# A change to a kernel

A Trainium2 kernel in raw Bass. Each change is traced through the code before it is run; then its result is given, and at the end why.

## The inputs

From the reference program:

~~~python
D_MODEL = 2048
BATCH = 1
SEQ = 256
DEPTH = 1
GLA_HEADS = 4
GLA_KEY_DIM = D_MODEL // 2
GLA_VALUE_DIM = D_MODEL
GLA_HEAD_K = GLA_KEY_DIM // GLA_HEADS
GLA_HEAD_V = GLA_VALUE_DIM // GLA_HEADS
GK_RANK = 16
GATE_LOGIT_NORMALIZER = 16.0
CHUNK = 64
CONV_WIDTH = D_MODEL
CONV_K = 3
FFN_HIDDEN = ((8 * D_MODEL + 3 * 256 - 1) // (3 * 256)) * 256
EPS = 1e-6
IN_SPLITS = [
    GLA_KEY_DIM,
    GLA_KEY_DIM,
    GLA_VALUE_DIM,
    GLA_VALUE_DIM,
    GK_RANK,
    CONV_WIDTH,
    CONV_WIDTH,
    CONV_WIDTH,
    D_MODEL,
    D_MODEL,
]
IN_COLS = int(sum(IN_SPLITS))
SPLIT_IDX = [int(i) for i in np.cumsum(IN_SPLITS)[:-1]]
HYENA_WIDTH = 1024
CONV_WIDTH_2 = 3
FILTER_EMB_DIM = 33
FILTER_HIDDEN = 64
DECAY_TARGET = 1e-2
FAST_DECAY_PCT = 0.3
SLOW_DECAY_PCT = 1.5
DECAY_SHIFT = 0.05
N_HEADS = 8
QK_NOPE_DIM = 128
QK_ROPE_DIM = 64
V_HEAD_DIM = 128
Q_LORA_RANK = 512
KV_LORA_RANK = 256
ROPE_THETA = 10000.0
Q_BLOCK = 128
ATTN_WIDTH = N_HEADS * V_HEAD_DIM
def setup_inputs(seed=0):
    out = dict(first_inputs(seed))
    for name, value in second_inputs(seed + 1).items():
        if name != "x":
            out[name + "_2"] = value
    return out
def setup_inputs(seed=0):
    import zlib
    import numpy as np
    out = dict(_drawn_inputs(seed))
    spreads = {}
    factors = {'b_gk_up': 2.764,
     'gla_norm_w': 5.776,
     'ffn_norm_w': 2.753,
     'hyena_conv_b_2': 2.846,
     'filt_b1_2': 3.19,
     'filt_b2_2': 2.746,
     'ffn_conv_b_2': 4.978}
    for name, (base, spread) in spreads.items():
        noise = np.random.default_rng([zlib.crc32(name.encode()), seed]).standard_normal(out[name].shape)
        drawn = base * np.exp(spread * noise) if base else spread * noise
        out[name] = __import__('jax').numpy.asarray(drawn.astype(out[name].dtype))
    for name, factor in factors.items():
        out[name] = (out[name] * factor).astype(out[name].dtype)
    return out
~~~

## The kernel

This version passes the check below. Parts that the changes do not touch are left out, as marked.

~~~python
from contextlib import ExitStack, contextmanager
import numpy as np
import concourse.bass as bass
from concourse import mybir
F32 = mybir.dt.float32
F32R = mybir.dt.float32r
ALU = mybir.AluOpType
ACT = mybir.ActivationFunctionType
AX = mybir.AxisListType
P = 128
D = 2048
S = 256
# ... lines 13 to 17 left out
GT = FT // GROUPS
# ... lines 19 to 44 left out
FORMS = 14
PASSES = COLS // 2
FF_UNITS = 2 * GT + PASSES * FORMS
# ... lines 48 to 54 left out
FF_TILES = 2 * GT + 2 * COLS
class Steps:
    def __init__(self, engine, sem):
        self.engine, self.sem, self.n, self.run = engine, sem, 0, 0
# ... lines 59 to 65 left out
    def loop(self, count, per, start=0):
# ... lines 67 to 70 left out
        self.n, self.run = first + count * per, 0
def k_blocks(u, run=0):
    if isinstance(run, int):
# ... lines 74 to 87 left out
NH = 8
ROPE = 64
QK_SCALE = (P + ROPE) ** -0.5
EMB, FILT = 33, 64
U_LAT = U_FF1 + GROUPS * FF_UNITS
U_HY = U_LAT + QT + KVT + 1
N_HY = 4
U_UQ = U_HY + N_HY
U_UK = U_UQ + 3
U_UV = U_UK + 2
U_HY2 = U_UV + 2
U_WO2 = U_HY2 + 3 * HT - N_HY
U_FF2 = U_WO2 + DT
# ... lines 101 to 125 stand in the diff
    def take(slot):
        count[slot] += 1
        return slot, count[slot]
    u = 0
    while u < N_UNITS:
        if any(s <= u < s + GROUPS * FF_UNITS and (u - s) % FF_UNITS >= 2 * GT for s in (U_FF1, U_FF2)):
            for n, (place, _) in enumerate(PIECES):
                pieces[u, n] = take(order[place])
            for form, n in PIECE_OF.items():
                units[u + form] = pieces[u, n]
            order = [order[n] for n in NEXT_SLOTS]
            u += FORMS
# ... lines 138 to 155 left out
def build_program(nc, d, out):
    ctx = ExitStack()
    with ctx:
# ... lines 159 to 312 left out
        lo_made = sem("lo_made")
        hi_used = sem("hi_used")
        lo_used = sem("lo_used")
# ... lines 316 to 445 left out
        snapped = sem("snapped")
# ... lines 447 to 458 left out
        PASS_STARTS = [s + g * FF_UNITS + 2 * GT + p * FORMS for s in (U_FF1, U_FF2) for g in range(GROUPS) for p in range(PASSES)]
        def sums_before(u):
            return 4 * PASS_STARTS.index(u)
        SUM_OF = {M_5: 1, M_6: 2, M_7: 3, M_4: 4}
        WEIGHT_SUMS = {s + form: sums_before(s) + n for s in PASS_STARTS for form, n in SUM_OF.items()}
        def next_unit(u, run):
            return isinstance(run, int) and U_FF2 <= u + run < U_FF2 + 2
# ... lines 466 to 469 left out
        def made(u, run):
            if next_unit(u, run):
                return u + run
            return U_FF2 + 2 if isinstance(run, int) and u + run == U_FF2 - 1 else run + (u + 1)
        def splits(u, run):
            return 2 if isinstance(run, int) and u + run == U_FF2 + 1 else 1
        def consumed(u, run):
            if isinstance(run, int) and U_FF2 <= u + run < U_FF2 + 4:
# ... lines 478 to 481 left out
        def _(sp):
# ... lines 483 to 488 left out
                sp.dma_start(raw[:, slot, 0:width], src[index][:, 0:width]).then_inc(raw_loaded[slot], 16)
            def load(u0, src, n, width):
                with sp.Fori(0, n // 4) as i:
                    for j in range(4):
                        unit(u0 + j, 4 * i, src, 4 * i + j, width)
            def down_loads(u, src):
                for n in range(len(PIECES)):
                    slot = PIECE_RAW[u, n][0]
                    if n < 4:
# ... lines 498 to 504 stand in the diff
            sp.dma_start(h[:, 0:2], d["x"][:, 0:2]).then_inc(x_loaded[0], 16)
            sp.dma_start(h[:, 2:4], d["x"][:, 2:4]).then_inc(x_second, 16)
            sp.sem_inc(raw_loaded[0], 16)
            for g in range(4):
                part_ = slice(512 * g, 512 * (g + 1))
                sp.dma_start(raw[:, 1, part_], d["w_in"][0][:, part_]).then_inc(raw_loaded[1] if g == 3 else first_loaded[g], 16)
                if g < 3:
                    load_x(g + 1)
            unit(2, 0, d["w_in"], 1, 2048)
# ... lines 514 to 527 left out
            for g in range(GROUPS):
# ... lines 529 to 532 left out
                for p in range(PASSES):
                    down_loads(U_FF1 + g * FF_UNITS + 2 * GT + p * FORMS, d["w_down"][g, p])
# ... lines 535 to 545 left out
            sp.wait_ge(lo_used, U_HY2)
# ... lines 547 to 574 left out
            for g in range(GROUPS):
                u0 = U_FF2 + g * FF2_UNITS
                if g:
                    load(u0, d["w_up"][g], 2 * GT, 2048)
                for p in range(PASSES):
                    down_loads(u0 + 2 * GT + p * FORMS, d["w_down_2"][g, p])
                    if g and p == 0:
                        sp.wait_ge(lo_used, u0 + 2 * GT)
# ... lines 583 to 587 left out
            for half in range(2):
                cols = slice(256 * half, 256 * (half + 1))
                sp.wait_ge(fin_made, 2 * COLS + half)
                sp.dma_start(out[1, :, D - 512 + 256 * half:D - 256 + 256 * half], h_tok[:, COLS - 1, 1, cols]).then_inc(out_stored, 16)
            sp.wait_ge(out_stored, 16 * (2 * COLS + 1))
        @block.scalar
        def _(act):
            step = Steps(act, act_step)
            def settle():
                act.sem_inc(act_settled, 1)
            def split(u, run=0):
                if k_blocks(u, run) is None:
                    return
                kt = k_blocks(u, run)
                if u in WEIGHT_SUMS:
                    act.wait_ge(w_summed, WEIGHT_SUMS[u])
                else:
                    act.wait_ge(raw_loaded[UNIT_RAW[u][0]], raw_count(u, run))
                if u > SPLIT:
                    act.wait_ge(hi_used, consumed(u, run))
                    if not next_unit(u, run):
                        act.wait_ge(lo_made, made(u - SPLIT, run))
                act.activation(hi_part(u, run)[:, 0:kt * P], raw_of(u)[:, 0:kt * P], ACT.Copy).then_inc(hi_made, splits(u, run))
            def mixed(t, run, done, n=1):
                b = bank(t)
                act.wait_ge(lo_used, done)
# ... lines 614 to 671 left out
            with act.Fori(0, HEADS // 2) as i:
                for g in range(2):
# ... lines 674 to 676 left out
                    act.wait_ge(lo_used, 8 * i + (U_V + 4 * g + 4))
# ... lines 678 to 712 left out
            def output_gates(hd):
                u, t = U_OUT + 8 * hd, T_OUT + 4 * hd
                for n, into in ((0, g_tok), (1, m_tok)):
# ... lines 716 to 719 left out
                    act.wait_ge(lo_used, u + 4 * n + 4)
# ... lines 721 to 739 left out
            for n in range(COLS):
# ... lines 741 to 748 left out
                if n == 1:
                    act.wait_ge(lo_used, U_WO + 4)
# ... lines 751 to 759 left out
            for g in range(GROUPS):
                u0, t0 = U_FF1 + g * FF_UNITS, T_FF1 + g * FF_TILES
                v0, g0 = 3 * DT + g * GT, DT + 2 + g * GT
                def gated(run, pairs, ahead=0):
                    for p in range(2):
                        u, t = u0 + 2 * p, t0 + 2 * p
# ... lines 766 to 775 left out
                if g == 0:
# ... lines 777 to 779 left out
                    split(u0 + 2)
# ... lines 781 to 788 left out
                u1, t1 = u0 + 2 * GT, t0 + 2 * GT
                def v_square(n):
                    for c in range(2):
                        act.wait_ge(h_added, 4 * COLS + 2 * n + c + 1)
                        if n or c:
                            act.wait_ge(x_squared if n and c == 0 else v_squared, 2 * n + c)
                        act.activation(squares[:], h_tok[:, n, c], ACT.Square, scale=D ** -0.5,
                                       accum_out=s_v[:, c, n:n + 1]).then_inc(v_squared, 1)
                def x_square(n):
                    for c in range(2):
                        act.wait_ge(h_read, 2 * n + c + 1)
                        act.wait_ge(v_squared if c == 0 else x_squared, 2 * n + (2 if c == 0 else 1))
                        act.activation(squares[:], h_tok[:, n, c], ACT.Square, scale=D ** -0.5,
                                       accum_out=s_x[:, c, n:n + 1]).then_inc(x_squared, 1)
                def both_high(n):
                    tokens_high(n, DT, lambda m: both_gain[:, m:m + 1])
# ... lines 805 to 820 stand in the diff
                        act.wait_ge(lo_used, u1 + FORMS)
                        act.sem_inc(small_made, 2 * COLS)
            def root_of(made_, number, into, mean, done):
                act.wait_ge(made_, number)
                act.activation(into, mean, ACT.Sqrt, bias=column("eps", 0)).then_inc(done, 1)
            v_square(3)
            tokens_high(COLS - 1, DT, lambda m: both_gain[:, m:m + 1])
            x_square(3)
            split(U_LAT + 2)
            root_of(v_mean, 1, r_h[:], r_h[:], v_root)
# ... lines 831 to 843 left out
            def mixer_part(s):
# ... lines 845 to 847 left out
                if s == 2:
                    for n, (a, b) in enumerate(LATENTS):
# ... lines 850 to 902 left out
            for n in range(3 * HT):
                u, t, _ = hyena_unit(n)
# ... lines 905 to 909 left out
                if n == N_HY - 1:
# ... lines 911 to 919 left out
                    for u in range(U_UV, U_HY2):
# ... lines 921 to 924 left out
                        act.wait_ge(lo_used, u + 1)
# ... lines 926 to 932 left out
            def attn_branch(q):
                t = T_WO2 + 2 * q
                act.wait_ge(lo_used, U_WO2 + 2 * q + 2)
# ... lines 936 to 1006 left out
            for g in range(GROUPS):
                u0, t0 = U_FF2 + g * FF2_UNITS, T_FF2 + g * FF2_TILES
                v0, g0 = V_FF2 + g * GT, G_FF2 + g * GT
                def gated(run, pairs, ahead=1, last=False):
                    for p in range(2):
                        u, t = u0 + 2 * p, t0 + 2 * p
# ... lines 1013 to 1026 left out
                else:
                    split(u0 + 2)
# ... lines 1029 to 1033 left out
                u1, t1 = u0 + 2 * GT, t0 + 2 * GT
# ... lines 1035 to 1042 left out
                def first_out(u, t, form, done, c, k):
                    act.wait_ge(lo_used, u + done + 1)
                    act.activation(ff_out[:, c, k], acc[:, bank(t + form)], ACT.Copy).then_inc(snapped, 1)
                for p in range(PASSES):
                    u, t = u1 + FORMS * p, t1 + 4 * p
                    for form in range(FORMS):
                        split(u + form + 2)
                        if g == 0 and form == M_5:
                            first_out(u, t, 3, M_1, 2 * p, 0)
                            first_out(u, t, 2, M_5, 2 * p + 1, 1)
                        if g == 0 and form == M_6:
                            first_out(u, t, 3, M_6, 2 * p + 1, 0)
                        if g == 0 and form == M_7:
                            first_out(u, t, 3, M_7, 2 * p, 1)
# ... lines 1057 to 1063 stand in the diff
                            out_square(2 * p, 0)
                            out_square(2 * p, 1)
                if g:
                    for k in range(2):
                        out_square(COLS - 1, k)
                        root_of(out_mean, k + 1, r_out[:, k:k + 1], r_out[:, k:k + 1], out_root)
        @block.gpsimd
        def _(pool):
            pool.memset(w_gk[:], 0.0).then_inc(gk_cleared, 1)
            pool.memset(gkl[:], 0.0).then_inc(gk_cleared, 1)
            pool.wait_ge(folded, 3)
            pool.wait_ge(lat_squared, QT)
            pool.tensor_tensor(mix_sq[:, 0:2], mix_sq[:, 0:2], mix_sq[:, 2:4], ALU.add).then_inc(folded, 1)
            pool.wait_ge(folded, 4)
            pool.tensor_tensor(mix_sq[:, 0], mix_sq[:, 0], mix_sq[:, 1], ALU.add).then_inc(folded, 1)
        @block.vector
        def _(dve):
            step = Steps(dve, dve_step)
            def split(u, run=0):
                if k_blocks(u, run) is None:
                    return
                kt = k_blocks(u, run)
                dve.wait_ge(hi_made, made(u, run))
                if u > SPLIT:
                    dve.wait_ge(lo_used, consumed(u, run))
                dve.tensor_tensor(lo_part(u, run)[:, 0:kt * P], raw_of(u)[:, 0:kt * P],
                                  hi_part(u, run)[:, 0:kt * P], ALU.subtract).then_inc(lo_made, splits(u, run))
            def total(t, run, n=1):
                b = bank(t)
                if step.n:
                    step.wait()
                dve.wait_ge(small_made, run + (t + n))
                if n == 1:
                    dve.tensor_tensor(tmp[:, b % 2], acc[:, b, 0:S], small[:, b % 2], ALU.add).then_inc(acc_free, 1)
# ... lines 1098 to 1313 left out
            def weight_sum(u, n):
                if n == 1:
                    dve.wait_ge(x_sums_lo, 3 * (sums_before(u) // 8 + 1))
                    piece_loaded(u, B_11)
                    piece_loaded(u, B_12)
                    out_, a, b = w_sum[:], piece(u, B_12), piece(u, B_11)
                if n == 2:
                    dve.wait_ge(lo_made, u + M_5 + 1)
                    piece_loaded(u, B_22)
                    out_, a, b = w_sum[:], piece(u, B_22), w_sum[:]
                if n == 3:
                    out_, a, b = piece(u, B_12), piece(u, B_22), piece(u, B_12)
                if n == 4:
                    dve.wait_ge(lo_made, u + M_2 + 1)
                    dve.wait_ge(w_summed, sums_before(u) + 2)
                    out_, a, b = piece(u, B_21), piece(u, B_21), w_sum[:]
                dve.tensor_tensor(out_, a, b, ALU.subtract).then_inc(w_summed, 1)
            def hidden_sums(n, ready):
# ... lines 1332 to 1335 left out
                for m, (out_, a, b, op) in enumerate(((x_22, x_21, x_22, ALU.add), (x_21, x_11, x_21, ALU.subtract),
# ... lines 1337 to 1339 left out
            def hidden_low(n):
                for m, (out_, x, high_) in enumerate(((s_14_lo[:], x_sums[:, 4:8], s_14_hi[:]),
# ... lines 1342 to 1345 left out
            def snap(u, bnk, form, out_):
                dve.wait_ge(lo_used, u + form + 1)
                dve.tensor_tensor(out_, out_, acc[:, bnk], ALU.add).then_inc(snapped, 1)
            dve.wait_ge(x_tok_loaded, 16)
            for n in range(COLS):
                for m in range(4):
                    if m == 3:
                        dve.wait_ge(lo_used, U_WO + 4 * n + 4)
# ... lines 1354 to 1366 left out
            step(dve.reciprocal(r_w[:], r_w[:]))
            step.wait()
            for c in range(2):
                dve.tensor_scalar(diag[:, c], ident[:], r_w[:, c:c + 1], None, ALU.mult).then_inc(diag_made, 1)
            tokens_low(COLS - 1, 0, 2 * DT, ffn_gain)
            for g in range(GROUPS):
                u0, t0 = U_FF1 + g * FF_UNITS, T_FF1 + g * FF_TILES
                v0, g0 = 3 * DT + g * GT, DT + 2 + g * GT
                def gated(run, pairs, ahead=0, last=False):
                    for p in range(2):
# ... lines 1377 to 1388 stand in the diff
                        dve.tensor_tensor(hid[:, m, S:2 * S], tmp[:, 3], hid[:, m, 0:S], ALU.subtract).then_inc(op_lo, 1)
                if g == 0:
                    split(u0 + 2)
                    dve.wait_ge(r_spread, 1)
                    step(dve.tensor_copy(rstd[:], aux[:, 0, 0:S]))
                    step.wait()
                if g == 0:
                    gated(0, 0, ahead=1)
                with dve.Fori(1 - g, GT // 2 - 2) as i:
                    gated(4 * i, 2 * i)
# ... lines 1399 to 1402 left out
                u1, t1 = u0 + 2 * GT, t0 + 2 * GT
# ... lines 1404 to 1415 left out
                def added(n, u, form):
                    dve.wait_ge(lo_used, u + form + 1)
                    dve.wait_ge(snapped, 8 * g + 4 * (n // 2) + 4)
                    h_add(n, t1 + 2 * n)
                    dve.wait_ge(h_added, 2 * COLS * (g + 1) + 2 * n + 2)
                    dve.sem_inc(acc_free, 2)
                for p in range(PASSES):
                    u, t = u1 + FORMS * p, t1 + 4 * p
                    b_11, b_21, b_12, b_22 = (bank(t + n) for n in range(4))
                    for form in range(FORMS):
                        if form == M_6:
# ... lines 1427 to 1453 stand in the diff
                    step(dve.tensor_tensor(both_gain[:], vec[:, VEC["final_norm_w"]:VEC["final_norm_w"] + DT],
                                           vec[:, VEC["pre_mix_gain"]:VEC["pre_mix_gain"] + DT], ALU.mult))
            tokens_low(COLS - 1, DT, V_LAT, gain)
            final_gain(3)
            split(U_LAT + 2)
            dve.tensor_reduce(r_h[:], s_v[:], AX.X, ALU.add).then_inc(v_mean, 1)
            dve.wait_ge(x_squared, 2 * COLS)
            step(dve.tensor_reduce(r_x[:], s_x[:], AX.X, ALU.add))
            dve.wait_ge(v_root, 1)
            step(dve.reciprocal(r_h[:], r_h[:]))
# ... lines 1464 to 1501 left out
            def rotary(n, x):
                dve.wait_ge(tables_loaded, 32)
                tiles = NH // 2 if n == 0 else 1
                dve.wait_ge(rotated, 2 - n)
                turned = aux[:, 0:2].rearrange("p b (a s) -> p (b a) s", s=S) if n == 0 else aux[:, 2:3, 0:S]
                cos, sin = (rope[:, a:a + 1].broadcast_to([P, tiles, S]) for a in range(2))
                step.wait()
                step(dve.tensor_tensor(tmp[:, 0:tiles], turned, sin, ALU.mult))
                step(dve.tensor_tensor(x[:], x[:], cos, ALU.mult))
                step.wait()
                dve.tensor_tensor(x[:], x[:], tmp[:, 0:tiles], ALU.add).then_inc(roped, 1)
# ... lines 1513 to 1603 left out
            def mixer_part(s):
                if s == 0:
                    for n, (a, b) in enumerate(LATENTS):
# ... lines 1607 to 1610 left out
                if s == 1:
                    step.wait()
                    for n, (a, b) in enumerate(LATENTS):
# ... lines 1614 to 1619 left out
                if s == 2:
                    for n, (a, b) in enumerate(LATENTS):
# ... lines 1622 to 1724 left out
            def hyena_branch(q, c):
# ... lines 1726 to 1728 left out
                else:
                    dve.wait_ge(lo_used, U_WO2 + 2 * q + 2)
# ... lines 1731 to 1805 left out
                dve.tensor_scalar(diag[:, c], ident[:], r_ff[:, c:c + 1], None, ALU.mult).then_inc(diag_made, 1)
            split(U_FF2 + 3)
            dve.wait_ge(r_spread, 3)
            step(dve.tensor_copy(rstd[:], aux[:, 0, 0:S]))
            step.wait()
            for g in range(GROUPS):
                u0, t0 = U_FF2 + g * FF2_UNITS, T_FF2 + g * FF2_TILES
                v0, g0 = V_FF2 + g * GT, G_FF2 + g * GT
                def gated(run, pairs, ahead=0, last=False):
                    for p in range(2):
# ... lines 1816 to 1823 stand in the diff
                        step(dve.tensor_scalar(tmp[:, 2], tmp[:, 0], column("ffn_conv_w", k + FT), column("ffn_conv_b", k), ALU.mult, ALU.add))
                        step.wait()
                        step(dve.scalar_tensor_tensor(tmp[:, 2, 1:S], tmp[:, 0, 0:S - 1], column("ffn_conv_w", k), tmp[:, 2, 1:S], ALU.mult, ALU.add))
                        step.wait()
                        dve.scalar_tensor_tensor(tmp[:, 2, 0:S - 1], tmp[:, 0, 1:S], column("ffn_conv_w", k + 2 * FT), tmp[:, 2, 0:S - 1],
# ... lines 1829 to 1834 stand in the diff
                        dve.tensor_tensor(hid[:, m, S:2 * S], tmp[:, 3], hid[:, m, 0:S], ALU.subtract).then_inc(op_lo, 1)
                if g == 0:
                    gated(0, 0, ahead=2)
                with step.loop(GT // 2 - 3 + g, 6, start=1 - g) as i:
                    gated(4 * i, 2 * i)
                hidden_sums(GROUPS + g, v0 + 8)
                gated(2 * GT - 8, GT - 4)
                hidden_low(GROUPS + g)
                gated(2 * GT - 4, GT - 2, last=True)
                u1, t1 = u0 + 2 * GT, t0 + 2 * GT
                def out_sum(c, k):
# ... lines 1846 to 1852 stand in the diff
                    dve.wait_ge(out_added, 2 * COLS - 1 + k)
                    step(dve.tensor_tensor(ff_end[:, k], ff_out[:, COLS - 1, k], last_row[:, 3 * 512:], ALU.mult))
                def out_gain(c, k):
                    if c == 0 and k == 0:
                        dve.wait_ge(row_loaded, 32)
                    dve.wait_ge(out_squared, 2 * c + k + 1)
                    step(dve.tensor_tensor(ff_out[:, c, k], ff_out[:, c, k], last_row[:, c * 512:(c + 1) * 512], ALU.mult))
                def out_sums(k):
                    dve.wait_ge(out_squared, 2 * COLS - 1 + k)
                    dve.tensor_reduce(r_out[:, k:k + 1], s_out[:, k], AX.X, ALU.add).then_inc(out_mean, 1)
# ... lines 1863 to 1870 left out
                def out_part(c, u, form):
                    dve.wait_ge(lo_used, u + form + 1)
                    dve.wait_ge(snapped, 4 * len(PASS_STARTS) - 16 + 4 * (c // 2) + 4)
                    for k in range(2):
                        dve.tensor_tensor(ff_out[:, c, k], ff_out[:, c, k], acc[:, bank(t1 + 2 * c + k)], ALU.add).then_inc(acc_free, 1)
                def out_sum_both(c):
                    for k in range(2):
                        out_sum(c, k)
                    dve.wait_ge(out_added, 2 * c + 2)
                    dve.sem_inc(acc_free, 2)
                for p in range(PASSES):
                    u, t = u1 + FORMS * p, t1 + 4 * p
                    b_11, b_21, b_12, b_22 = (bank(t + n) for n in range(4))
                    for form in range(FORMS):
                        if g and form == M_6:
# ... lines 1886 to 1914 stand in the diff
                            out_gain(2 * p, 0)
                            out_gain(2 * p, 1)
            out_sum(COLS - 1, 0)
            end_gain(0)
            out_sums(0)
            out_rstd(0)
            for c in range(COLS - 1):
                finished(c, 0)
            out_sum(COLS - 1, 1)
            end_gain(1)
# ... lines 1925 to 1932 left out
        def _(pe):
# ... lines 1934 to 1941 left out
            def low(u, run, bnk, x, kt, k0=0, final=True):
                pe.wait_ge(lo_made, run + (u + 1))
                for k in range(kt):
                    last = pe.matmul(acc[:, bnk, S:2 * S], w_lo[:, u % SPLIT, k * P:(k + 1) * P], x[:, k0 + k, 0:S],
                                     start=False, stop=final and k == kt - 1)
                last.then_inc(lo_used, 1)
# ... lines 1948 to 1953 left out
            def first_two(u, t, x, v0, parts, between=None):
                for n, (j, start, end) in enumerate(parts):
# ... lines 1956 to 1971 left out
                    if end == DT:
                        last.then_inc(lo_used, 1)
            def by_tokens(u, t, x, k0, n, first, final, tokens=(0, 1), release=True, ready=None, between=None, more=False):
# ... lines 1975 to 1989 left out
                for k in range(n):
                    for c in tokens:
                        last = pe.matmul(acc[:, bank(t + c)], x[:, k0 + k, c * P:(c + 1) * P], lo_part(u, 0)[:, k * 512:(k + 1) * 512],
                                         start=False, stop=(final and k == n - 1), skip_group_check=more)
                if release:
                    last.then_inc(lo_used, 1)
                return last
            def product(u, t, x_hi, x_lo, first=False, final=False, more=False):
                pe.wait_ge(hi_made, u + 1)
                for k in range(4):
                    w = w_hi[:, u % SPLIT, k * 512:(k + 1) * 512]
                    pe.matmul(acc[:, bank(t)], x_hi(k), w, start=(first and k == 0), stop=False,
                              skip_group_check=more)
                    last = pe.matmul(acc[:, bank(t)], x_lo(k), w, start=False, stop=False, skip_group_check=more)
                last.then_inc(hi_used, 1)
                pe.wait_ge(lo_made, u + 1)
                for k in range(4):
                    last = pe.matmul(acc[:, bank(t)], x_hi(k), w_lo[:, u % SPLIT, k * 512:(k + 1) * 512],
                                     start=False, stop=(final and k == 3), skip_group_check=more)
                last.then_inc(lo_used, 1)
            def hidden(k0, c):
                return tuple((lambda k, half=half: hid[:, k0 + k, half * S + c * P:half * S + (c + 1) * P]) for half in range(2))
# ... lines 2012 to 2022 stand in the diff
                                             w_hi[:, u % SPLIT, k * 512:(k + 1) * 512], start=False, stop=False,
# ... lines 2024 to 2031 stand in the diff
            def down(u, t, v1, group, p, after=None, staggered=False):
                b_11, b_21, b_12, b_22 = range(t, t + 4)
                snaps = sums_before(u)
                def plain(form, t_, k0, first=False, final=False):
                    ready = {k: (op_lo, v1 + k0 + k + 1) for k in range(4)} if p == 0 else None
                    by_tokens(u + form, t_, hid, k0, 4, first, final, ready=ready, more=t_ == b_12)
                    if after:
# ... lines 2039 to 2063 stand in the diff
                    return
                for c in range(2):
                    for form, k0 in ((PLAIN_5, 12), (PLAIN_6, 16)):
                        last = by_tokens(u + form, b_12, hid, k0, 4, False, form == PLAIN_6, tokens=(c,), release=(c == 1), more=True)
                    if c == 0:
                        last.then_inc(last_half, 1)
            IN_TURN = ((0, 0, 12), (1, 0, DT // 2), (0, 12, DT), (1, DT // 2, DT))
            def turn_tokens(n, added, lo):
                pe.wait_ge(h_added, added + 2 * n + 2)
                pe.wait_ge(op_lo, lo + 4 * n)
# ... lines 2074 to 2079 left out
            def column_sums(dst, tiles):
                for k, tile in enumerate(tiles):
                    last = pe.matmul(dst, ones[:], tile, start=(k == 0), stop=(k == len(tiles) - 1))
# ... lines 2083 to 2088 left out
            for g in range(4):
                for j in range(2):
                    for half in range(2):
# ... lines 2092 to 2102 left out
                        if g == 3:
                            last.then_inc(lo_used if half else hi_used, 1)
# ... lines 2105 to 2119 left out
            def values(run, trun, u0, t, between=None):
                pe.wait_ge(acc_free, trun + (t + 2))
                for m in range(4):
                    u = u0 + m
# ... lines 2124 to 2138 left out
                    last.then_inc(lo_used, 1)
# ... lines 2140 to 2146 left out
            def head_part(hd, slot):
# ... lines 2148 to 2162 left out
                if slot == 2:
                    pe.wait_ge(o_parts_made, 3 * hd + 3)
                    settle()
                    for dst, parts in ((0, ((0, 0),)), (1, ((1, 0), (2, 1)))):
                        products = [(s, v, n, c) for n, c in parts for s, v in ((sc_hi, v_hi), (sc_lo, v_hi), (sc_hi, v_lo))]
                        for m, (s, v, n, c) in enumerate(products):
# ... lines 2169 to 2202 left out
            for g in range(GROUPS):
                u0, t0 = U_FF1 + g * FF_UNITS, T_FF1 + g * FF_TILES
                if g == 0:
                    first_two(u0, t0, xa, 2 * DT, IN_TURN, between=lambda: turn_tokens(COLS - 1, 0, 2 * DT))
                    for c in range(2):
                        pe.wait_ge(diag_made, c + 1)
                        last = pe.matmul(aux[:, 0, c * P:(c + 1) * P], ones[:], diag[:, c], start=True, stop=True)
                    last.then_inc(r_spread, 1)
                    for j in range(2, 4):
                        unit(u0 + j, 0, t0 + j, 0, xa)
                first = 1 if g == 0 else 0
                with pe.Fori(first, GT // 2) as i:
                    for j in range(4):
                        unit(u0 + j, 4 * i, t0 + j, 4 * i, xa)
# ... lines 2217 to 2223 stand in the diff
                    down(u1 + FORMS * p, t1 + 4 * p, v1, g, p, after)
            first_two(U_LAT, T_LAT, xa, V_LAT, IN_TURN, between=lambda: turn_tokens(COLS - 1, 4 * COLS, V_LAT))
            for j in range(2, U_HY - U_LAT):
                unit(U_LAT + j, 0, T_LAT + j, 0, xa)
                if j == 2:
                    pe.wait_ge(diag_made, 4)
                    for c in range(2):
                        last = pe.matmul(aux[:, 0, c * P:(c + 1) * P], ones[:], diag[:, c], start=True, stop=True)
                    last.then_inc(r_spread, 1)
            def latent_projections():
                t = T_UQ
                for u in range(U_UQ, U_UV):
# ... lines 2236 to 2242 left out
                    for c in range(4):
# ... lines 2244 to 2255 left out
                        last.then_inc(lo_used if c == 3 else quarter_made, 1)
                    t += 4
                for u in range(U_UV, U_HY2):
# ... lines 2259 to 2272 left out
                    last.then_inc(lo_used, 1)
# ... lines 2274 to 2314 left out
            def spectrum(n, inputs, made):
                cols = slice(n * S, (n + 1) * S)
                for table, x in enumerate(inputs):
# ... lines 2318 to 2391 left out
            for n in range(3 * HT):
                u, t, _ = hyena_unit(n)
# ... lines 2394 to 2430 left out
            def first_part(i):
# ... lines 2432 to 2434 left out
                for j in range(2):
# ... lines 2436 to 2450 left out
                    if i == 2 * COLS - 1:
                        last.then_inc(lo_used, 1)
# ... lines 2453 to 2457 left out
            for g in range(GROUPS):
                u0, t0 = U_FF2 + g * FF2_UNITS, T_FF2 + g * FF2_TILES
                if g == 0:
                    unit(u0 + 2, 0, t0 + 2, 0, xa)
# ... lines 2462 to 2466 left out
                    unit(u0 + 3, 0, t0 + 3, 0, xa)
                with pe.Fori(1 - g, GT // 2) as i:
                    for j in range(4):
                        unit(u0 + j, 4 * i, t0 + j, 4 * i, xa)
                u1, t1, v1 = u0 + 2 * GT, t0 + 2 * GT, V_FF2 + g * GT
                for p in range(PASSES):
                    down(u1 + FORMS * p, t1 + 4 * p, v1, GROUPS + g, p, staggered=g == GROUPS - 1 and p == PASSES - 1)
def _layout(i):
# ... lines 2475 to 2481 left out
    def by_columns(w):
        w = w.reshape(GROUPS, GT, P, PASSES, 2, 512)
        return f(np.stack([np.concatenate([w[:, k, :, :, n] for k, n in blocks_], -1) for _, blocks_ in PIECES], 1).transpose(0, 3, 1, 2, 4))
# ... lines 2485 to 2532 left out
    for n, name in enumerate(("filt_b1_2", "filt_freq1_2", "filt_b2_2", "filt_freq2_2")):
# ... lines 2534 to 2571 left out
~~~

## The check

Each version is built for the chip and then run in the instruction-level simulator with its race detector on. The run must end, and the outputs must be finite and agree with the reference within bounds. A version can fail by a data race, a semaphore race, a deadlock, NaN or inf, wrong values, a read of memory that it has not written, or a refusal by the build. The simulator fills memory that was never written with NaN and refuses most reads of bytes that still belong to an earlier tile.

## Change 1, to the kernel above

~~~diff
--- before.py
+++ after.py
@@ -101,25 +101,25 @@
 FF2_UNITS = 2 * GT + PASSES * FORMS
 FF2_TILES = 2 * GT + 2 * COLS
 N_UNITS = U_FF2 + GROUPS * FF2_UNITS
-PLAIN_1, M_1, M_5, M_2, PLAIN_2, M_6, M_3, M_7, PLAIN_3, M_4, MIXED, PLAIN_4, PLAIN_5, PLAIN_6 = range(FORMS)
+PLAIN_1, PLAIN_2, M_1, M_5, M_2, PLAIN_3, M_6, M_3, M_7, MIXED, PLAIN_4, M_4, PLAIN_5, PLAIN_6 = range(FORMS)
 PIECES = (
     (0, ((8, 0), (9, 0), (10, 0), (11, 0))),
     (1, ((0, 0), (1, 0), (2, 0), (3, 0))),
     (2, ((4, 1), (5, 1), (6, 1), (7, 1))),
     (3, ((0, 1), (1, 1), (2, 1), (3, 1))),
+    (0, ((12, 0), (13, 0), (14, 0), (15, 0))),
     (0, ((4, 0), (5, 0), (6, 0), (7, 0))),
-    (1, ((12, 0), (13, 0), (14, 0), (15, 0))),
     (1, ((16, 0), (17, 0), (18, 0), (19, 0))),
-    (2, ((20, 0), (21, 0), (20, 1), (21, 1))),
-    (3, ((8, 1), (9, 1), (10, 1), (11, 1))),
-    (1, ((12, 1), (13, 1), (14, 1), (15, 1))),
+    (1, ((20, 0), (21, 0), (20, 1), (21, 1))),
+    (2, ((8, 1), (9, 1), (10, 1), (11, 1))),
+    (3, ((12, 1), (13, 1), (14, 1), (15, 1))),
     (0, ((16, 1), (17, 1), (18, 1), (19, 1))),
 )
-B_11, B_22, B_12, B_21 = 1, 2, 3, 4
-PIECE_OF = {PLAIN_1: 0, M_1: B_11, M_2: B_21, M_3: B_22, PLAIN_2: 5, PLAIN_3: 6, MIXED: 7, PLAIN_4: 8, PLAIN_5: 9, PLAIN_6: 10,
+B_11, B_22, B_12, B_21 = 1, 2, 3, 5
+PIECE_OF = {PLAIN_1: 0, M_1: B_11, M_2: B_21, M_3: B_22, PLAIN_2: 4, PLAIN_3: 6, MIXED: 7, PLAIN_4: 8, PLAIN_5: 9, PLAIN_6: 10,
             M_7: B_12, M_4: B_21}
-FREED_BY = (None, None, None, None, PLAIN_1, M_1, PLAIN_2, M_3, M_7, PLAIN_3, M_4)
-NEXT_SLOTS = (2, 3, 1, 0)
+FREED_BY = (None, None, None, None, PLAIN_1, PLAIN_2, M_1, PLAIN_3, M_3, M_7, M_4)
+NEXT_SLOTS = (1, 2, 3, 0)
 def raw_places():
     order, count = list(range(RAW)), [0] * RAW
     units, pieces = {}, {}
@@ -498,7 +498,7 @@
                         sp.wait_ge(lo_made, u + n - 3)
                     else:
                         sp.wait_ge(lo_made, u + FREED_BY[n] + 1)
-                    if n == 5:
+                    if n == 6:
                         sp.wait_ge(w_summed, sums_before(u) + 1)
                     sp.dma_start(raw[:, slot], src[n]).then_inc(raw_loaded[slot], 16)
             sp.dma_start(low_raw[:], d["w_gk_low"]).then_inc(low_loaded, 16)
@@ -805,16 +805,15 @@
                 for p in range(PASSES):
                     u = u1 + FORMS * p
                     for form in range(FORMS):
+                        if g and form == PLAIN_5:
+                            v_square(2 * p)
                         split(u + form + 2)
-                        if g and p and form == PLAIN_2:
+                        if g and p and form == M_7:
                             v_square(1)
-                        if g and p and form == PLAIN_3:
+                        if g and p and form == MIXED:
                             both_high(1)
-                        if g and p and form == MIXED:
                             x_square(1)
-                        if g and form == PLAIN_4:
-                            v_square(2 * p)
-                        if g and form == PLAIN_6:
+                        if g and form == PLAIN_5:
                             both_high(2 * p)
                             x_square(2 * p)
                     if p == 0:
@@ -1057,7 +1056,7 @@
                         if g == 0 and form == PLAIN_6 and p == 0:
                             act.wait_ge(lo_used, u1 + FORMS)
                             act.sem_inc(small_made, 2 * COLS)
-                        if g and p and form == PLAIN_2:
+                        if g and p and form == M_7:
                             out_square(1, 0)
                             out_square(1, 1)
                         if g and form == PLAIN_5:
@@ -1377,12 +1376,12 @@
                         u, t, m = u0 + 2 * p, t0 + 2 * p, bass.ds(pairs + p, 1)
                         if p or ahead < 1:
                             split(u + 2, run)
-                        if last and p:
-                            weight_sum(u0 + 2 * GT, 1)
                         total(t, run, 2)
                         dve.tensor_tensor(tmp[:, 0:2], tmp[:, 0:2], rstd2, ALU.mult).then_inc(gate_in, 1)
                         if p or ahead < 2:
                             split(u + 3, run)
+                        if last and p:
+                            weight_sum(u0 + 2 * GT, 1)
                         dve.wait_ge(gate_out, pairs + (g0 + 1 + p))
                         dve.tensor_tensor(tmp[:, 3], tmp[:, 2], tmp[:, 1], ALU.mult).then_inc(op_f32, 1)
                         dve.wait_ge(op_hi, pairs + (v0 + 1 + p))
@@ -1427,27 +1426,26 @@
                             snap(u, b_22, M_6, h_tok[:, 2 * p + 1, 0])
                         if form == M_7:
                             snap(u, b_22, M_7, h_tok[:, 2 * p, 1])
-                        if form == MIXED:
-                            added(2 * p, u, MIXED)
+                        if form == M_7:
+                            weight_sum(u, 4)
+                        if form == M_4:
+                            added(2 * p, u, M_4)
                         if form == PLAIN_6:
                             added(2 * p + 1, u, PLAIN_6)
                         split(u + form + 2)
-                        if form == PLAIN_1:
+                        if form == M_1:
                             weight_sum(u, 2)
                         if form == M_5:
                             snap(u, b_22, M_1, h_tok[:, 2 * p, 0])
                             snap(u, b_12, M_5, h_tok[:, 2 * p + 1, 1])
                         if form == M_2:
                             weight_sum(u, 3)
-                        if form == M_3:
-                            weight_sum(u, 4)
-                        if form == PLAIN_5 and p + 1 < PASSES:
+                        if form == PLAIN_6 and p + 1 < PASSES:
                             weight_sum(u + FORMS, 1)
-                        if g and p and form == PLAIN_3:
+                        if g and p and form == MIXED:
                             tokens_low(1, DT, V_LAT, gain)
-                        if g and p and form == M_4:
                             final_gain(1)
-                        if g and form == PLAIN_6:
+                        if g and form == PLAIN_5:
                             tokens_low(2 * p, DT, V_LAT, gain)
                             final_gain(2 * p)
                 if g == 0:
@@ -1816,8 +1814,6 @@
                         u, t, m, k = u0 + 2 * p, t0 + 2 * p, bass.ds(pairs + p, 1), pairs + (g * GT + p)
                         if p or ahead < 1:
                             split(u + 2, run)
-                        if last and p:
-                            weight_sum(u0 + 2 * GT, 1)
                         total(t, run, 2)
                         step(dve.tensor_tensor(tmp[:, 0:2], tmp[:, 0:2], rstd2, ALU.mult))
                         step.wait()
@@ -1829,6 +1825,8 @@
                                                  ALU.mult, ALU.add).then_inc(gate_in, 1)
                         if p or ahead < 2:
                             split(u + 3, run)
+                        if last and p:
+                            weight_sum(u0 + 2 * GT, 1)
                         dve.wait_ge(gate_out, pairs + (g0 + 1 + p))
                         dve.tensor_tensor(tmp[:, 3], tmp[:, 2], tmp[:, 1], ALU.mult).then_inc(op_f32, 1)
                         dve.wait_ge(op_hi, pairs + (v0 + 1 + p))
@@ -1846,7 +1844,7 @@
                     if c == COLS - 1 and k == 0:
                         dve.wait_ge(last_half, 1)
                     else:
-                        dve.wait_ge(lo_used, u1 + FORMS * (c // 2) + (PLAIN_6 if c % 2 else MIXED) + 1)
+                        dve.wait_ge(lo_used, u1 + FORMS * (c // 2) + (PLAIN_6 if c % 2 else M_4) + 1)
                     dve.wait_ge(snapped, 4 * len(PASS_STARTS) - 8 + 4 * (c // 2) + 4)
                     dve.tensor_tensor(ff_out[:, c, k], ff_out[:, c, k], acc[:, bank(t1 + 2 * c + k)], ALU.add).then_inc(out_added, 1)
                 def end_gain(k):
@@ -1886,29 +1884,29 @@
                             snap(u, b_22, M_6, ff_out[:, 2 * p + 1, 0])
                         if g and form == M_7:
                             snap(u, b_22, M_7, ff_out[:, 2 * p, 1])
-                        if form == MIXED:
+                        if form == M_7:
+                            weight_sum(u, 4)
+                        if form == M_4:
                             if g:
                                 out_sum_both(2 * p)
                             else:
-                                out_part(2 * p, u, MIXED)
+                                out_part(2 * p, u, M_4)
                         if form == PLAIN_6:
                             if g == 0:
                                 out_part(2 * p + 1, u, PLAIN_6)
                             elif p == 0:
                                 out_sum_both(1)
                         split(u + form + 2)
-                        if form == PLAIN_1:
+                        if form == M_1:
                             weight_sum(u, 2)
                         if g and form == M_5:
                             snap(u, b_22, M_1, ff_out[:, 2 * p, 0])
                             snap(u, b_12, M_5, ff_out[:, 2 * p + 1, 1])
                         if form == M_2:
                             weight_sum(u, 3)
-                        if form == M_3:
-                            weight_sum(u, 4)
-                        if form == PLAIN_5 and p + 1 < PASSES:
+                        if form == PLAIN_6 and p + 1 < PASSES:
                             weight_sum(u + FORMS, 1)
-                        if g and p and form == PLAIN_3:
+                        if g and p and form == MIXED:
                             out_gain(1, 0)
                             out_gain(1, 1)
                         if g and form == PLAIN_6:
@@ -2012,11 +2010,13 @@
             def sums_14(c):
                 return tuple((lambda k, s=s: s[:, k, c * P:(c + 1) * P]) for s in (s_14_hi, s_14_lo))
             SUMS_2 = tuple((lambda k, s=s: s[:, k]) for s in (s_2_hi, s_2_lo))
-            def both_columns(u, t):
+            def both_columns(u, t, snap):
                 b_11, b_21, b_12, b_22 = range(t, t + 4)
-                parts = ((20, b_11, b_21, False), (21, b_11, b_21, True), (20, b_12, b_22, False), (21, b_12, b_22, False))
+                parts = ((20, b_11, b_21), (21, b_11, b_21), (20, b_12, b_22), (21, b_12, b_22))
                 pe.wait_ge(hi_made, u + 1)
-                for k, (tile, *tiles, _) in enumerate(parts):
+                for k, (tile, *tiles) in enumerate(parts):
+                    if k == 2:
+                        pe.wait_ge(snapped, snap)
                     for c in range(2):
                         for half in range(2):
                             last = pe.matmul(acc[:, bank(tiles[c])], hid[:, tile, half * S + c * P:half * S + (c + 1) * P],
@@ -2024,8 +2024,9 @@
                                              skip_group_check=k > 1)
                 last.then_inc(hi_used, 1)
                 pe.wait_ge(lo_made, u + 1)
-                for k, (tile, *tiles, final) in enumerate(parts):
+                for k, (tile, *tiles) in enumerate(parts):
                     for c in range(2):
+                        final = k == 1 and c == 0
                         last = pe.matmul(acc[:, bank(tiles[c])], hid[:, tile, c * P:(c + 1) * P],
                                          w_lo[:, u % SPLIT, k * 512:(k + 1) * 512], start=False, stop=final, skip_group_check=k > 1)
                 last.then_inc(lo_used, 1)
@@ -2039,25 +2040,26 @@
                         after(form)
                 pe.wait_ge(acc_free, b_21 + 1)
                 plain(PLAIN_1, b_11, 8, first=True)
+                plain(PLAIN_2, b_11, 12)
                 pe.wait_ge(acc_free, b_22 + 1)
                 product(u + M_1, b_22, *hidden(0, 0), first=True, final=True)
                 pe.wait_ge(x_sums_lo, 3 * (group + 1))
                 product(u + M_5, b_12, *sums_14(1), first=True, final=True)
                 product(u + M_2, b_11, *hidden(4, 0))
-                plain(PLAIN_2, b_11, 12)
+                plain(PLAIN_3, b_11, 16)
                 pe.wait_ge(snapped, snaps + 1)
                 product(u + M_6, b_22, *SUMS_2, final=True, more=True)
                 pe.wait_ge(snapped, snaps + 2)
                 product(u + M_3, b_12, *sums_14(0), more=True)
                 pe.wait_ge(snapped, snaps + 3)
                 product(u + M_7, b_22, *hidden(0, 1), final=True, more=True)
-                plain(PLAIN_3, b_11, 16)
-                product(u + M_4, b_21, *hidden(4, 1))
                 if p == 0:
                     pe.wait_ge(op_lo, v1 + GT)
-                pe.wait_ge(snapped, snaps + 4)
-                both_columns(u + MIXED, t)
+                both_columns(u + MIXED, t, snaps + 4)
+                if after:
+                    after(MIXED)
                 plain(PLAIN_4, b_12, 8)
+                product(u + M_4, b_21, *hidden(4, 1), final=True)
                 if not staggered:
                     plain(PLAIN_5, b_12, 12)
                     plain(PLAIN_6, b_12, 16, final=True)
@@ -2217,7 +2219,7 @@
                 u1, t1, v1 = u0 + 2 * GT, t0 + 2 * GT, 3 * DT + g * GT
                 for p in range(PASSES):
                     def after(form):
-                        if g and p and form == PLAIN_3:
+                        if g and p and form == MIXED:
                             turn_tokens(1, 4 * COLS, V_LAT)
                         if g and form == PLAIN_5:
                             turn_tokens(2 * p, 4 * COLS, V_LAT)
~~~

### Trace

1. The diff, in order.
- Form numbering becomes PLAIN_1 0, PLAIN_2 1, M_1 2, M_5 3, M_2 4, PLAIN_3 5, M_6 6, M_3 7, M_7 8, MIXED 9, PLAIN_4 10, M_4 11, PLAIN_5 12, PLAIN_6 13. PIECES, `B_21 = 5`, PIECE_OF, FREED_BY and NEXT_SLOTS change the `raw` slots.
- SP: the `w_summed` wait moves from n 5 to n 6.
- ACT, first FFN: `v_square`, `both_high` and `x_square` move. ACT, second FFN: `out_square(1, ·)` moves to M_7.
- DVE: sum 1 goes behind `split(u + 3)` in `gated`. Sums 2, 4 and the next pass's sum 1 move. `added`, `out_part` and `out_sum` wait on M_4.
- PE: `both_columns` takes the snap count and a new stop rule. `down` is reordered and M_4 gets `final=True`. `after(MIXED)` triggers `turn_tokens(1, …)`.

2. Does PE consume units in index order? `down` now issues 0 PLAIN_1, 1 PLAIN_2, 2 M_1, 3 M_5, 4 M_2, 5 PLAIN_3, 6 M_6, 7 M_3, 8 M_7, 9 MIXED, 10 PLAIN_4, 11 M_4, 12, 13. That equals the new enumeration, so each `hi_made >= u+1` and `lo_used` count names the right unit.

3. Raw slots inside a pass. Place 0 holds pieces 0, 4, 5, 10; place 1 holds 1, 6, 7; place 2 holds 2, 8; place 3 holds 3, 9.
- Piece 4 waits `lo_made` u+1 (PLAIN_1) and piece 5 waits u+2 (PLAIN_2).
- Piece 6 overwrites B_11, read by M_1 and sum 1. It waits u+3 and, by `if n == 6`, sum 1.
- Piece 7 waits u+6.
- Piece 8 overwrites B_22, read by M_3 and by sums 2 and 3. Sum 3 is issued at DVE form 4, before `split(u+7)` at form 5. The Trainium skill gives the DVE queue as strict FIFO, and u+8 comes from that later split.
- Piece 9 waits u+9 (M_7, which reads rewritten B_12).
- Piece 10 waits u+12 (M_4, the last reader of B_21). Every slot is covered.

4. Slots across passes. Last users are place 1 MIXED (9), place 2 PLAIN_4 (10), place 3 PLAIN_5 (12), place 0 PLAIN_6 (13). NEXT_SLOTS (1, 2, 3, 0) hands them over in that order. With u' = u+14, the release counts are u'-4, u'-3, u'-1, u'. The waits `lo_made, u + n - 3` give u'-3, u'-2, u'-1, u'. All suffice. After four passes both the old permutation (0→2→1→3→0) and the new rotation are the identity, so slot order after the first FFN is unchanged, if the hidden ring step is also unchanged.

5. Could the host layout disagree? `by_columns` builds from PIECES. Piece 7 is (20,0),(21,0),(20,1),(21,1), matching `parts`; PLAIN_2 has tiles 12 to 15 for column half 0, and `plain(PLAIN_2, b_11, 12)` uses k0 12. PLAIN_3 has 16 to 19 with k0 16. PLAIN_4 to 6 have 8, 12, 16 in half 1, with k0 8, 12, 16. They match.

6. Weight sums. ACT needs sum 1 for M_5 at ACT form 1, sum 2 for M_6 at form 4, sum 3 for M_7 at form 6, sum 4 for M_4 at form 9.
- DVE makes sum 2 at form 2. Its `lo_made, u + M_5 + 1` = u+4 comes from its own `split(u+3)` at form 1, and also implies that ACT saw sum 1.
- Sum 3 is at form 4 and sum 4 at form 8, so `w_summed` order stays 1, 2, 3, 4. Sum 4 rewrites B_21 after `lo_made >= u+5`, so both M_2 readers are done; it waits for sum 2 before reading `w_sum`.
- Next sum 1 sits at form 13 after sum 4 and after M_6's split, so `w_sum` is free.

7. Does sum 1 behind `split(u1+1)` deadlock in the first pass? Unit u1+1 is now PLAIN_2, whose piece 4 needs `lo_made >= u1+1`. DVE makes that at `split(u + 2)` at the start of the last p = 1 trip, before `total`. Pieces 1 to 3 wait at most for u1. ACT's `gated` body is partly left out; the printed DVE lines need from ACT, before that split, only p = 0 work and `hi_made` of u1. No cycle shows.

8. Next pass: ACT `split(u'+1)` at form 13 needs piece 4, thus DVE's `split(u')` at form 12, which stands before `tokens_low`. ACT has made `hi` of u' at form 12 before `both_high`. Closed.

9. PSUM. PLAIN_1 starts b_11 and b_21 after `acc_free, b_21 + 1`; M_1 starts b_22 and M_5 starts b_12, after `acc_free, b_22 + 1`. M_6 writes b_22 after snap 1, M_3 writes b_12 after snap 2, M_7 writes b_22 after snap 3. MIXED parts 0 and 1 touch only b_11 and b_21 while snap 4 may read b_22; `if k == 2: pe.wait_ge(snapped, snap)` guards parts 2 and 3. The `lo` loop and PLAIN_4 follow that wait on the same queue. No two engines meet in a bank.

10. Group stops. b_11 last gets data at MIXED `lo` k = 1, c = 0, and `final = k == 1 and c == 0` closes it. b_21 stays open through MIXED and M_4's `final=True` closes it. Only M_1, M_5, PLAIN_1 carry `first`, so no partial sum is cleared; b_12 and b_22 later writes skip the group check as `more=True` or `k > 1`.

11. Readout. `added(2p, u, M_4)`, `out_part` and `out_sum` wait for `lo_used` u+12 and all four snaps. b_11 and b_21 are both complete then, being written by nothing afterwards in this pass. PE needs splits through u+11, and DVE at form 11 has done u+12, so no stall. The snaps keep M_1, M_5, M_6, M_7 in order, so the decomposition's values are the same. `acc_free` still gains two, then two.

12. Token work in the first FFN, group 1. Pass 0, form 12: ACT `v_square(0)` waits for `h_added`, given by DVE at form 11. PE `turn_tokens(0)` follows PLAIN_5. ACT `both_high(0)`, DVE `tokens_low(0)` and `final_gain(0)` follow, then `x_square(0)`. Could DVE `added(1)` at form 13 be needed by these? No, it concerns column 1. Pass 1: ACT `v_square(1)` at form 8 needs `x_squared >= 2`, already given; at form 9 `both_high(1)` and `x_square(1)` meet DVE `tokens_low(1)` and `final_gain(1)`, while PE turns column 1 through the explicit `after(MIXED)` once `op_lo` holds V_LAT+4 from column 0. At form 12 `v_square(2)` needs `x_squared >= 4`, given at form 9, and `turn_tokens(2)` needs V_LAT+8, given at form 9. The PSUM target of the turn is left out; its printed `op_lo` gate still orders reuse.

13. Second FFN. ACT `out_square(1, ·)` at form 8 uses pass 0's `out_sum_both(1)`; DVE `out_gain(1, ·)` at form 9 follows it. `first_out` at M_5, M_6, M_7 precedes the guarded PE writes. With `staggered`, PLAIN_5 and PLAIN_6 stay last, so `last_half` keeps its meaning, and M_4's wait belongs to column 2 only.

14. Hidden tiles: PLAIN_2 and PLAIN_3 wait for `op_lo` up to v1+16 and v1+20, and MIXED for v1+22 when p is 0. The later M_4 reads tiles 4 to 7, long ready.

15. Weighing. No fault follows from the printed lines. The riskiest new access is MIXED writing b_22 inside the loop while snap 4 reads it, closed by the wait at k == 2; next is piece 4 needed before sum 1, closed by DVE's earlier split of PLAIN_1. What remains is hidden ACT and turn code. The forecast is that the version passes.

Verdict before the run: it passes the check (chance of passing: 85 in 100).

### Result

The version failed with a data race.

~~~text
RaceCondition: Single-core race (core 0)
WRITE(raw_49) without proper synchronization with prior op WRITE(raw_49) that updates raw_loaded1 to 784, but this WRITE only waited on raw_loaded1 >= 768. Both are SDMA packets (numbered per (queue, engine) ring, over the whole run, in the order their producers registered them): prior is packets on HWDGE queue of SP (qSPDynamicHW) engines 0,1,2,3,4,5,6,7,8,9,10,11,12,13,14,15 (#209 on engine 0); current is packets on HWDGE queue of SP (qSPDynamicHW) engines 0,1,2,3,4,5,6,7,8,9,10,11,12,13,14,15 (#210 on engine 0): same ring (engine 0), but no packet from #209 up to (not including) #210 carrie [cut]
Prior Instruction I-362 :  SP DMACopy wait:S[lo_made]>=190 out=[dt.float32@raw_49_set+2048:[[8192, 128], [1, 2048]]] in=[dt.float32@in_w_down_set+1048576:[[2048, 128], [1, 2048]]] queue=qSPDynamicHW mode=Copy oob_is_err=True cce_op=AluOpType.bypass single_packet=False ant_dge_precooked=True  update:S[raw_loaded1]+=16
Current Instruction I-364 :  SP DMACopy wait:S[lo_made]>=191 out=[dt.float32@raw_49_set+2048:[[8192, 128], [1, 2048]]] in=[dt.float32@in_w_down_set+1310720:[[2048, 128], [1, 2048]]] queue=qSPDynamicHW mode=Copy oob_is_err=True cce_op=AluOpType.bypass single_packet=False ant_dge_precooked=True  update:S[raw_loaded1]+=16
~~~

## Trying a fix

The message, cut in its ring detail, names two SP writes of `raw` slot 1. The prior waits `lo_made` 190, the current 191; their source offsets are pieces 4 and 5, so the pass starts at u = 189. Piece 4 brings `raw_loaded1` to 784, but the current write is ordered only after 768. Unit 190 is split in the last `gated` trip, likely as `split(u + 3, run)` with u = `u0 + 2`, run 40. `UNIT_RAW[u][0]` and `raw_of(u)` go by `u0 + 5`, place 1. M_1 lay there; renumbering makes unit 190 PLAIN_2, piece 4, place 0. So `lo_made` 191 never covers piece 4, and the wrong bytes are split. A repair must use the unit's own slot; both `split` functions serve both FFNs, whereas ACT's `gated` calls are left out.

~~~diff
--- before.py
+++ after.py
@@ -600,4 +600,6 @@
                     return
                 kt = k_blocks(u, run)
+                if isinstance(run, int) and u + run - 1 in PASS_STARTS:
+                    u, run = u + run, 0
                 if u in WEIGHT_SUMS:
                     act.wait_ge(w_summed, WEIGHT_SUMS[u])
@@ -1083,4 +1085,6 @@
                     return
                 kt = k_blocks(u, run)
+                if isinstance(run, int) and u + run - 1 in PASS_STARTS:
+                    u, run = u + run, 0
                 dve.wait_ge(hi_made, made(u, run))
                 if u > SPLIT:
~~~

ACT now waits for piece 4 in its own slot before `hi_made`, and DVE reads that slot before `lo_made` 191, so piece 5 follows both the load and its readers. The counts keep the same sum of u and run. ACT now waits for DVE's split of PLAIN_1, which stands before `total`, so no cycle is expected. The risks are the left-out `gated` bodies, should they not pass a Python int, and a later fault in the reordered passes. Chance of passing: 74 in 100.

The patched version passed the check.

The run confirms the cause, and that the left-out `gated` calls at the tail pass a Python int; the patch cures the fault, though the patched version was not run on a chip. The unshifted u would also name the unit's own slot if PLAIN_2's piece were made the first one in place 1 and B_11's moved elsewhere, with the release waits to match (not run). The tail's PLAIN_1 split still takes its slot from the unshifted u, which agrees only while its piece stays in place 0.

## Why change 1 failed

A DMA's full completion count, not its place in the queue, shows that its bytes have landed. Within one ring a later write is not ordered behind an earlier write, as the Trainium skill's DMA page also has it. Before the change the tail's second unit was M_1, whose piece 1 lay in place 1, the slot that the unshifted u names because the run is a multiple of 4. A chip is harmed: the two writes can overlap, and PLAIN_2 is split from B_11's weights (not run).

The trace in hindsight. Step 7 stopped short. It named `u1+1` as PLAIN_2 with piece 4 and asked only about deadlock, not which slot its split reads. Step 3 took "piece 5 waits u+2 (PLAIN_2)" as if that count proved piece 4 had been read, so its conclusion "Every slot is covered" is false. Step 2 is right that the counts name the right unit, but a count does not show which slot that unit's split read.

Step 15 ranked the early need for piece 4 as closed by DVE's split of PLAIN_1. That split lets the load start but makes no one wait for its end. Its "No fault follows from the printed lines" is false: the printed `raw_of(u)` and `UNIT_RAW[u][0]` take no `run`, so at the tail they name the base unit's slot. The patched version adds that wait, and with it the ordering that step 7 examined for a cycle now really exists; the run found no deadlock.

To carry over. When a reordering moves which buffer slot a unit uses, recompute the slot at every call that passes a base unit plus an offset, above all the lookahead calls at a loop's tail. A count releases a slot only if it is ordered after the slot's load has landed and after the last read of it.
